# A change to a kernel

A Trainium2 kernel in Tile. Each change is traced through the code before it is run; then its result is given, and at the end why.

## The inputs

From the reference program:

~~~python
D_MODEL = 2048
BATCH = 1
SEQ = 256
DEPTH = 1
GDN_HEADS = 8
GDN_DK = D_MODEL // 16
GDN_DV = D_MODEL // GDN_HEADS
GDN_QK = GDN_HEADS * GDN_DK
GDN_V = GDN_HEADS * GDN_DV
CONV_WIDTH = 4
RET_HEADS = 8
RET_DK = D_MODEL // 16
RET_DV = D_MODEL // RET_HEADS
RET_QK = RET_HEADS * RET_DK
RET_V = RET_HEADS * RET_DV
ROPE_BASE = 10000.0
CHUNK = 64
D_FF = ((8 * D_MODEL // 3 + 255) // 256) * 256
EPS = 1e-6
IN_SPLITS = (2 * GDN_QK + GDN_V, GDN_V, GDN_HEADS, GDN_HEADS,
             RET_QK, RET_QK, RET_V, RET_V, D_MODEL, D_MODEL)
N_IN = sum(IN_SPLITS)
kernel_name = "hybrid_gdn_retention_gated_merge"
_drawn_inputs = setup_inputs
def setup_inputs(seed: int = 0) -> dict:
    key = jax.random.key(seed)
    ks = jax.random.split(key, 16)
    f32 = jnp.float32
    x = jax.random.normal(ks[0], (BATCH, SEQ, D_MODEL), f32)
    norm1_w = 1.0 + 0.02 * jax.random.normal(ks[1], (DEPTH, D_MODEL), f32)
    w_in = jax.random.normal(ks[2], (DEPTH, D_MODEL, N_IN), f32) * D_MODEL ** -0.5
    conv_w = jax.random.normal(ks[3], (DEPTH, CONV_WIDTH, 2 * GDN_QK + GDN_V), f32) * CONV_WIDTH ** -0.5
    a_log = jnp.log(jax.random.uniform(ks[4], (DEPTH, GDN_HEADS), f32, 1.0, 16.0))
    dt = jnp.exp(jax.random.uniform(ks[5], (DEPTH, GDN_HEADS), f32, float(np.log(1e-3)), float(np.log(1e-1))))
    dt_bias = dt + jnp.log(-jnp.expm1(-dt))
    gdn_norm_w = 1.0 + 0.02 * jax.random.normal(ks[6], (DEPTH, GDN_DV), f32)
    ret_norm_w = 1.0 + 0.02 * jax.random.normal(ks[7], (DEPTH, RET_V), f32)
    w_out = jax.random.normal(ks[8], (DEPTH, D_MODEL, D_MODEL), f32) * D_MODEL ** -0.5
    norm2_w = 1.0 + 0.02 * jax.random.normal(ks[9], (DEPTH, D_MODEL), f32)
    w_gate = jax.random.normal(ks[10], (DEPTH, D_MODEL, D_FF), f32) * D_MODEL ** -0.5
    w_up = jax.random.normal(ks[11], (DEPTH, D_MODEL, D_FF), f32) * D_MODEL ** -0.5
    w_down = jax.random.normal(ks[12], (DEPTH, D_FF, D_MODEL), f32) * D_FF ** -0.5
    norm_f_w = 1.0 + 0.02 * jax.random.normal(ks[13], (D_MODEL,), f32)
    return {"x": x, "norm1_w": norm1_w, "w_in": w_in, "conv_w": conv_w, "a_log": a_log,
            "dt_bias": dt_bias, "gdn_norm_w": gdn_norm_w, "ret_norm_w": ret_norm_w,
            "w_out": w_out, "norm2_w": norm2_w, "w_gate": w_gate, "w_up": w_up,
            "w_down": w_down, "norm_f_w": norm_f_w}
def setup_inputs(seed=0):
    import zlib
    import numpy as np
    out = dict(_drawn_inputs(seed))
    spreads = {}
    factors = {'norm1_w': 3.097,
     'gdn_norm_w': 26.863,
     'ret_norm_w': 26.787,
     'norm2_w': 12.971,
     'norm_f_w': 7.703}
    for name, (base, spread) in spreads.items():
        noise = np.random.default_rng([zlib.crc32(name.encode()), seed]).standard_normal(out[name].shape)
        drawn = base * np.exp(spread * noise) if base else spread * noise
        out[name] = __import__('jax').numpy.asarray(drawn.astype(out[name].dtype))
    for name, factor in factors.items():
        out[name] = (out[name] * factor).astype(out[name].dtype)
    return out
~~~

## The kernel

This version passes the check below. Parts that the changes do not touch are left out, as marked.

~~~python
from contextlib import ExitStack
import concourse.bass as bass
import concourse.tile as tile
from concourse import mybir
from concourse._compat import with_exitstack
F32 = mybir.dt.float32
F32R = mybir.dt.float32r
AF = mybir.ActivationFunctionType
ALU = mybir.AluOpType
P = 128
D = 2048
KT = D // P
S = 256
NC = S // P
EPS = 1e-6
# ... lines 16 to 18 left out
NWARM = 10
HOLD, SUMS_AT = 2, 14
EARLY = 28
Q2 = 2
SQ = 4
W_AT0, W_AT, W_TR0, W_TR = 6, 1, 5, 1
PAUSE_M, PAUSE_P = 2, 2
SP_BEFORE, SP_AFTER = 2, 1
SBLK = [(), (2, 3), (2, 3), (3,)]
SPOS = [(), ((7, 7), (16, 8)), ((6, 9), (15, 9)), ((10, 14),)]
SIDE = [(b, i) for b in range(NBLK) for i in SBLK[b]]
# ... lines 30 to 41 stand in the diff
C_MK = C_IC + 32
C_COS = C_MK + 5 * 32
C_SIN = C_COS + S
C_END = C_SIN + S
@with_exitstack
def kernel_body(
    ctx: ExitStack, tc: tile.TileContext,
    xT, wab, wqk, wtm, wsm, wout, wgate, wup, wst, wdown,
    w1, w2, wf, convw, alog, dtb, gnw, rnw, cst, dmat, out,
):
    nc = tc.nc
    V, A_, PE, G = nc.vector, nc.scalar, nc.tensor, nc.gpsimd
    PSUM = bass.MemoryType.PSUM
    con = ctx.enter_context(tc.tile_pool(name="con", bufs=1))
    wts = ctx.enter_context(tc.tile_pool(name="wts", bufs=2))
    act = ctx.enter_context(tc.tile_pool(name="act", bufs=1))
    pp = ctx.enter_context(tc.tile_pool(name="pp", bufs=2, space=PSUM))
    mx = ctx.enter_context(tc.tile_pool(name="mx", bufs=2, space=PSUM))
    sp = ctx.enter_context(tc.tile_pool(name="sp", bufs=4, space=PSUM))
    turns_of = {"unit": 0, "mix": 0}
    sp_free = []
    def ps_sums(name):
        return sp.tile([P, 512], F32, tag="sp", name=name)
# ... lines 65 to 70 left out
    def ps_mix(name):
        if first[0] and unit[0] < EARLY:
            return ps_turn("mix", [("mx", mx), ("pp", pp)], name)
        return ps_turn("mix", [("mx", mx), ("sp", sp)] if sums_away() else [("mx", mx)], name)
    def ps_unit(name):
# ... lines 76 to 80 left out
    def find_free():
        pair = [u[1] == PAIR for u in units]
        sp_free[:] = [not any(pair[max(0, i - SP_AFTER):i + SP_BEFORE]) for i in range(len(units))]
        busy = [i for i, p in enumerate(pair) if p]
        for i in busy:
            if i + 1 < len(units) and any(pair[i + 1:i + 8]):
                for k in range(i, i + 8):
                    sp_free[min(k, len(units) - 1)] = False
    units = []
    loaded = []
    events = {}
    done = [0]
# ... lines 93 to 95 left out
    def wtile(tag, name, dt=F32R):
        bufs = WBUFS[tag]
        if tag in more:
            pool, n = more[tag]
            n[0] += 1
            if n[0] % (bufs + 1) == 0:
                return pool.tile([P, 2048], dt, tag=tag, name=f"{tag}_{name}")
        return wts.tile([P, 2048], dt, tag=tag, name=f"{tag}_{name}", bufs=bufs)
    fetched = []
    def fetch_next(pieces=1):
        i = len(fetched)
        src, n, name, _ = units[i]
        raw = wtile("raw", name, F32)
        fetched.append(raw)
        if n == PAIR:
            fetch_pair(src, raw)
# ... lines 112 to 118 stand in the diff
    split_ins = {}
    def split_part(i, r):
        _, n, name, _ = units[i]
        if len(parts) == i:
            parts.append((wtile("hi", name), wtile("lo", name)))
        hi, lo = parts[i]
        w = fetched[i][:, 256:2048] if n == PAIR else fetched[i]
        ia = A_.activation(hi[:, r], w[:, r], AF.Copy)
        iv = V.tensor_tensor(out=lo[:, r], in0=w[:, r], in1=hi[:, r].bitcast(F32), op=ALU.subtract)
        split_ins[i] = ia.ins, iv.ins
    def load_next(pieces=1):
# ... lines 130 to 132 left out
        if len(parts) == i:
            split_part(i, slice(0, 1792 if units[i][1] == PAIR else units[i][1]))
        loaded.append(parts[i])
    def fetch_pair(src, raw):
        rv = raw.rearrange("p (s n) -> p s n", s=8)
        nc.sync.dma_start(raw[:, 0:1024], src)
        V.tensor_tensor(out=rv[:, 4:6], in0=rv[:, 0:1].to_broadcast([P, 2, 256]), in1=rv[:, 1:3], op=ALU.subtract)
        V.tensor_tensor(out=rv[:, 6], in0=rv[:, 2], in1=rv[:, 4], op=ALU.subtract)
        V.tensor_tensor(out=rv[:, 7], in0=rv[:, 3], in1=rv[:, 6], op=ALU.subtract)
    def after(n, fn):
        events.setdefault(done[0] + n, []).append(fn)
    def chain(gen):
        def step():
            try:
                next(gen)
            except StopIteration:
                return
            after(1, step)
        step()
    def run_units(upto=None):
        while unit[0] < (len(units) if upto is None else upto):
            i = unit[0]
            ahead = i + 1 + (AHEAD if first[0] else AHEAD2)
            while len(fetched) < min(len(units), ahead + FETCH):
                fetch_next()
            while len(loaded) < min(len(units), ahead):
                load_next()
            hi, lo = loaded[i]
            loaded[i] = fetched[i] = parts[i] = None
            unit[0] += 1
            done[0] += 1 if units[i][1] != PAIR or not first[0] else 0
            units[i][3](hi, lo)
            for fn in events.pop(done[0], []):
                fn()
    def flush():
        while events:
            done[0] += 1
            for fn in events.pop(done[0], []):
                fn()
    def feature_major(src, nk, ah, al, name, evac):
        o = []
        def begin():
            o.append(ps_unit(f"ps_{name}")[:, :S])
        def products(hi, lo, k0, k1):
            for k in range(k0, k1):
                PE.matmul(o[0], hi[:, k * P:(k + 1) * P], ah[:, k, :], start=(k == 0), stop=False)
                PE.matmul(o[0], hi[:, k * P:(k + 1) * P], al[:, k, :], start=False, stop=False)
            for k in range(k0, k1):
                PE.matmul(o[0], lo[:, k * P:(k + 1) * P], ah[:, k, :], start=False, stop=(k == nk - 1))
        def compute(hi, lo):
            begin()
            g = nk if unit[0] != 3 or not first[0] else nk // Q2
            for k in range(0, nk, g):
                products(hi, lo, k, k + g)
            evac(o[0])
        compute.steps = begin, products, lambda: evac(o[0])
        units.append((src, nk * P, name, compute))
    def start_pair(before):
        c = [units[i][3].steps for i in range(2)]
        for i in range(2):
            fetched.append(wtile("raw", units[i][2], F32))
            parts.append((wtile("hi", units[i][2]), wtile("lo", units[i][2])))
            loaded.append(parts[i])
        for q in range(4):
            before(q)
            r = slice(512 * q, 512 * q + 512)
            for i in range(2):
                nc.sync.dma_start(fetched[i][:, r], units[i][0][:, r])
                split_part(i, r)
        def both(*_):
            for begin, _, _ in c:
# ... lines 204 to 207 left out
            for _, _, end in c:
                end()
        w = parts[:2]
        units[0] = units[0][:3] + (lambda hi, lo: None,)
        units[1] = units[1][:3] + (both,)
    def token_major(src, uh, ul, name, evac, bank):
        pst = []
        def part(kg):
            def compute(hi, lo):
                if kg == 0:
                    pst.extend(bank(f"ps_{name}_{c}") for c in range(NC))
                for c in range(NC):
                    for j in range(4):
                        k = kg * 4 + j
                        w = hi[:, j * 512:(j + 1) * 512]
                        PE.matmul(pst[c], uh[:, k, c * P:(c + 1) * P], w, start=(k == 0), stop=False)
                        PE.matmul(pst[c], ul[:, k, c * P:(c + 1) * P], w, start=False, stop=False)
                for c in range(NC):
                    for j in range(4):
                        k = kg * 4 + j
                        PE.matmul(pst[c], uh[:, k, c * P:(c + 1) * P], lo[:, j * 512:(j + 1) * 512],
                                  start=False, stop=(k == KT - 1))
                if kg == 3:
                    evac(pst)
# ... lines 232 to 237 stand in the diff
        def lhs(h):
            def a(j, k, c):
                return (ah if h else al)[:, 2 * j + k, c * P:(c + 1) * P]
            def m(j, i):
                return (sh if h else sl)[:, j, i]
            return (
                (lambda j: a(j, 0, 0), 0, 2, 0),
                (lambda j: a(j, 1, 0), 2, 0, 0),
                (lambda j: a(j, 1, 1), 6, 1, 0),
                (lambda j: m(j, 0), 3, 3, 0),
                (lambda j: m(j, 1), 5, 0, 1),
# ... lines 249 to 251 left out
        def part(j):
            def compute(hi, lo):
                if j == 0:
                    T.extend(ps_sums(f"pst_{name}_{i}") for i in range(4))
                for w, h in ((hi, True), (hi, False), (lo, True)):
                    for op, slot, bank, half in lhs(h):
                        PE.matmul(T[bank][:, half * S:(half + 1) * S], op(j), w[:, slot * 256:(slot + 1) * 256],
                                  start=(j == 0 and w is hi and h and half == 0),
                                  stop=(j == KT // 2 - 1 and w is lo), skip_group_check=True)
                if j == KT // 2 - 1:
                    if before:
                        before()
                    finish()
            return compute
        def two(t):
            return t.rearrange("p (a b) -> p a b", a=2)
        def finish():
            Z, s1 = zt(name)
            A_.activation(s1, T[2][:, 0:S], AF.Copy)
            V.tensor_tensor(out=Z[:, 0:2], in0=two(T[0]), in1=s1.unsqueeze(1).to_broadcast([P, 2, S]), op=ALU.add)
            V.tensor_tensor(out=Z[:, 2], in0=T[2][:, S:], in1=Z[:, 1], op=ALU.add)
            V.tensor_tensor(out=Z[:, 3:5], in0=T[3][:, 0:S].unsqueeze(1).to_broadcast([P, 2, S]), in1=Z[:, 1:3],
                            op=ALU.add)
            V.tensor_tensor(out=Z[:, 2:4], in0=two(T[1]), in1=Z[:, 2:4], op=ALU.add)
            then((Z[:, 0:4:3], Z[:, 2:5:2]))
        return [(src[j], PAIR, f"{name}_{j}", part(j)) for j in range(KT // 2)]
    def token_sums(hw, sm, shq, slq):
        A = hw.rearrange("p (a b) t -> p a b t", a=2)
        a11, a21, a12, a22 = A[:, :, 0, 0:P], A[:, :, 0, P:S], A[:, :, 1, 0:P], A[:, :, 1, P:S]
        V.tensor_tensor(out=sm[:, :, 0], in0=a21, in1=a22, op=ALU.add)
        V.tensor_tensor(out=sm[:, :, 2], in0=a21, in1=a11, op=ALU.subtract)
        V.tensor_tensor(out=sm[:, :, 1], in0=sm[:, :, 0], in1=a11, op=ALU.subtract)
        V.tensor_tensor(out=sm[:, :, 3], in0=a12, in1=sm[:, :, 1], op=ALU.subtract)
        def fl4(t):
            return t.rearrange("p a b t -> p (a b t)")
        A_.activation(fl4(shq), fl4(sm), AF.Copy)
        V.tensor_tensor(out=fl4(slq), in0=fl4(sm), in1=fl4(shq).bitcast(F32), op=ALU.subtract)
    def spread(main, other, lead=1, tail=0):
        out, k = [], 0
        span = max(len(main) - lead - tail, 1)
        for i, u in enumerate(main):
            out.append(u)
            upto = min(len(other), max(0, (i + 1 - lead) * len(other) // span)) if i + 1 > lead else 0
            while k < upto:
                out.append(other[k])
                k += 1
        return out + other[k:]
    w1s = con.tile([P, KT], F32, name="w1s")
    cs = con.tile([P, C_END], F32, name="cs")
    ident = cs[:, C_ID:C_ID + P]
    uincl = cs[:, C_U:C_U + P]
    lstr = cs[:, C_L:C_L + P]
    ones = con.tile([P, P], F32, name="ones")
    V.memset(ones, 1.0)
    wz = wts.tile([P, 2048], F32R, tag="lo", name="wz", bufs=WBUFS["lo"])
# ... lines 307 to 311 left out
    mhalf = con.tile([P, 16], F32, name="mhalf")
# ... lines 313 to 315 left out
    def rms_scale(ss, r, name):
        t = con.tile([P, NC], F32, tag="rms_t", name=f"rms_{name}")
        V.tensor_scalar(out=t, in0=ss, scalar1=1.0 / D, scalar2=EPS, op0=ALU.mult, op1=ALU.add)
        G.tensor_tensor(out=r, in0=t, in1=mhalf[:, :NC], op=ALU.pow)
        pb = ps_mix(f"rb_{name}")
        dg = con.tile([P, NC, P], F32, tag="rms_d", name=f"dg_{name}")
        for c in range(NC):
            V.tensor_scalar(out=dg[:, c], in0=ident, scalar1=r[:, c:c + 1], scalar2=None, op0=ALU.mult)
            PE.matmul(pb[:, c * P:(c + 1) * P], ones, dg[:, c], start=True, stop=True)
        return pb
    uh = act.tile([P, KT, S], F32R, tag="a0", name="uh")
    ul = act.tile([P, KT, S], F32R, tag="a1", name="ul")
    xs = act.tile([P, KT, S], F32, tag="a2", name="xs")
    xq = act.tile([P, KT, S], F32, tag="a3", name="xq")
# ... lines 330 to 332 left out
    def t1(name, n=S):
        return mixp.tile([P, 260], F32, tag="t1", name=name, bufs=T1B)[:, :n]
    def t2(name):
        return mixp.tile([P, 512], F32, tag="t2", name=name, bufs=T2B)
    def mt(shape, tag, name, dt=F32):
        return mixp.tile(shape, dt, tag=tag, name=name)
# ... lines 339 to 350 left out
    def z_tiles(name):
        return mt([P, 5, S], "Z", f"Z_{name}"), t1(f"s1_{name}")
    def flat(t):
        return t.rearrange("p a b -> p (a b)")
    def v4(ps, n=P):
        return ps[:, :4 * n].rearrange("p (a b) -> p a b", a=4)
    def cb4(off, n):
        return cs[:, off:off + n].unsqueeze(1).to_broadcast([P, 4, n])
    def conv_unit(b, i, name, dst, then):
        def evac(o):
            if done[0] <= HOLD + 1:
                after(HOLD + 1 - done[0], lambda: finish(o))
            else:
                finish(o)
        def finish(o):
            cb = t1(f"cb_{name}", S + 3)
            G.memset(cb[:, 0:3], 0.0)
            V.tensor_tensor(out=cb[:, 3:], in0=o, in1=rstd_b, op=ALU.mult)
            cv = t1(f"cv_{name}")
            w = cvw[:, b * 8 + i]
            A_.activation(cv, cb[:, 0:S], AF.Copy, scale=w[:, 0:1])
            for j in range(1, 4):
                V.scalar_tensor_tensor(out=cv, in0=cb[:, j:j + S], scalar=w[:, j:j + 1], in1=cv,
                                       op0=ALU.mult, op1=ALU.add)
            sg = t1(f"sg_{name}")
            A_.activation(sg, cv, AF.Sigmoid)
            d = dst()
            V.tensor_tensor(out=d, in0=cv, in1=sg, op=ALU.mult)
            then(d)
# ... lines 380 to 385 left out
    class Merged:
        def __init__(self, part):
            self.part = part
        def __getitem__(self, r):
            _, k, t = r
            return mm[k // (KT // 2)][:, self.part, k % (KT // 2), t]
# ... lines 392 to 399 left out
    def sums_of_u():
        mm["ush"] = act.tile([P, KT // 2, 4, P], F32R, tag="a3", name="ush")
        for q in range(4):
            sa, sv = split_ins[unit[0]]
            with tc.issue_after(sa), tc.issue_after(sv):
                hw = mt([P, 5, S], "Z", f"hw_{q}")[:, 0:4]
                for j in range(4):
                    A_.activation(hw[:, j], xs[:, 4 * q + j], AF.Copy, scale=w1s[:, 4 * q + j:4 * q + j + 1])
                sm = mt([P, NC, 512], "oa", f"sm_{q}").rearrange("p a (b t) -> p a b t", b=4)
# ... lines 409 to 411 left out
    class LateSums:
        def __getitem__(self, r):
            return mm["ush"][r]
    def block(b):
        hs = slice(2 * b, 2 * b + 2)
        T = {}
        def norms(kind, src):
# ... lines 419 to 423 left out
            for p in range(4):
                A_.activation(t1(f"jn_{kind}{b}{p}", P), ps[:, p * P:(p + 1) * P], AF.Square,
                              accum_out=s0[:, p // 2, p % 2:p % 2 + 1])
            ss = mt([P, NC, 2], f"ss{kind}", f"sse_{kind}{b}")
# ... lines 428 to 443 left out
        def head_then(nxt=None, wait=1):
            def then(d):
                if nxt:
                    after(wait, nxt)
            return then
        def triangle():
# ... lines 450 to 539 left out
            vs, qT, at = T["vs"], T["q"], T["at"]
            oa = T["oa"] = mt([P, NC, 512], "oa", f"oa_{b}")
            def two(name, lhs, rhs):
                ps = ps_mix(f"{name}_{b}")
                for h in range(2):
                    PE.matmul(ps[:, h * S:(h + 1) * S], lhs(h), rhs(h), start=True, stop=True)
                return ps
# ... lines 547 to 574 left out
            for c in range(NC):
                for h in range(2):
                    jk = t1(f"jk_{b}_{c}_{h}")
# ... lines 578 to 580 left out
            V.tensor_scalar(out=rqs, in0=T["rq"], scalar1=DK ** -0.5, scalar2=None, op0=ALU.mult)
# ... lines 582 to 593 left out
        def attn():
# ... lines 595 to 604 left out
            at = T["at"] = mt([P, 4, P], "at", f"at_{b}")
# ... lines 606 to 609 left out
        def v_then(h, d):
            def then(vt):
                T[f"vt{h}{d}"] = vt
                if d == 1:
                    after(2 if b == 0 and h == 0 else 1, lambda: v_tokens(h))
            return then
        def v_tokens(h):
# ... lines 617 to 622 left out
            for d in range(2):
                for c in range(NC):
                    PE.transpose(out=pv[:, c * S + d * P:c * S + (d + 1) * P], in_=T[f"vt{h}{d}"][:, c * P:(c + 1) * P],
                                 identity=ident)
# ... lines 627 to 629 left out
        def rot_evac(i):
            def evac(o):
                if i == 0:
                    T["rot"] = mt([P, 4, S], "rv", f"rot_{b}")
                ra = t1(f"ra_{b}_{i}")
                rb_ = t1(f"rb_{b}_{i}")
                V.tensor_tensor(out=ra, in0=o, in1=cosr, op=ALU.mult)
                V.tensor_tensor(out=rb_[0:64], in0=o[64:128], in1=sinr[64:128], op=ALU.mult)
                V.tensor_tensor(out=rb_[64:128], in0=o[0:64], in1=sinr[0:64], op=ALU.mult)
                V.tensor_tensor(out=T["rot"][:, i], in0=ra, in1=rb_, op=ALU.add)
                if i == 3:
                    after(1, scores)
# ... lines 642 to 686 left out
        def gate_evac(i, which, silu):
            def evac(pst):
                if which + "_done" not in T:
                    after(1, lambda: evac(pst))
                    return
                left[0] -= 1
                if left[0] == 0 and b == NBLK - 1:
                    with tc.high_priority(offset=100):
                        run(pst)
                else:
                    run(pst)
            def run(pst):
                o = T[which]
                for c in range(NC):
                    sg = halves(t2(f"gs_{b}_{i}_{c}"))
# ... lines 702 to 708 left out
                        mm["last"] = V.tensor_tensor(out=halves(T["oa"][:, c]), in0=halves(T["oa"][:, c]),
                                                     in1=halves(T["ob"][:, c]), op=ALU.add).ins
# ... lines 711 to 718 left out
        def merge(j):
# ... lines 720 to 723 left out
            for i in range(2):
                for c in range(NC):
                    f = (2 * j + i) * P
                    PE.transpose(out=ps[:, i * S + c * P:i * S + (c + 1) * P], in_=oa[:, c, f:f + P],
                                 identity=ident)
            if b // 2 not in mm:
                if j == 0:
                    mm["wait"] = flat(mt([P, 5, S], "Z", "wait"))
                A_.activation(mm["wait"][:, 512 * j:512 * j + 512], ps, AF.Copy)
# ... lines 733 to 747 left out
        sides = []
        evacs = [rv_evac] + [gate_evac(i, *g) for i, g in
                             enumerate((("ob", True), ("ob", False), ("oa", True), ("oa", False)))]
        for i, evac in enumerate(evacs):
# ... lines 752 to 754 left out
            else:
                token_major(wtm[MAIN.index((b, i))], uh, ul, f"t{i}" + n,
                            lambda pst, evac=evac: evac([t.rearrange("p (a b) -> p a b", a=2) for t in pst]),
# ... lines 758 to 760 left out
        else:
            src, m, name, compute = units[start]
            units[start] = src, m, name, lambda hi, lo: (compute(hi, lo), prefetch())
        main = units[start:]
        del units[start:]
        return main, sides
    mains, streams = [], []
    for b in range(NBLK):
        main, sides = block(b)
        for i, side in enumerate(sides):
            streams.append((len(mains) + SPOS[b][i][0], SPOS[b][i][1], side))
        mains += main
    for at, over, side in reversed(streams):
# ... lines 774 to 811 left out
        V.tensor_tensor(out=cosr, in0=cosr, in1=rstd_b, op=ALU.mult)
        V.tensor_tensor(out=sinr, in0=sinr, in1=rstd_b, op=ALU.mult)
    def decay():
        V.tensor_tensor(out=wabs, in0=wabs, in1=w1s.unsqueeze(2).to_broadcast([P, KT, 32]), op=ALU.mult)
        pabT = ps_mix("pabT")
        for k in range(KT):
            r = slice(32 * (k % 4), 32 * (k % 4) + 32)
            PE.matmul(pabT[r, 0:S], wabs[:, k], xs[:, k], start=(k < 4), stop=(k >= KT - 4), skip_group_check=True)
        abT = t1("abT")
        V.tensor_copy(abT, pabT[:, 0:S])
        yield
        pab = ps_mix("pab")
        for c in range(NC):
            PE.matmul(pab[:, c * 16:(c + 1) * 16], abT[:, c * P:(c + 1) * P], cs[:, C_IC:C_IC + 16],
# ... lines 826 to 831 left out
        V.tensor_tensor(out=av, in0=ab[:, :, 8:16], in1=dt8.unsqueeze(1).to_broadcast([P, NC, 8]), op=ALU.add)
        A_.activation(beta, ab[:, :, 0:8], AF.Sigmoid)
# ... lines 834 to 838 left out
        A_.activation(tex, tabs, AF.Exp, scale=-1.0)
        tln = mt([P, NC, 8], "tln", "tln")
        A_.activation(tln, tex, AF.Ln, bias=1.0)
        sp = mt([P, NC, 8], "sp", "sp")
        gt = mt([P, NC, 8], "gt", "gt")
        V.scalar_tensor_tensor(out=sp, in0=av, scalar=0.0, in1=tln, op0=ALU.max, op1=ALU.add)
        V.scalar_tensor_tensor(out=gt, in0=sp, scalar=-1.0, in1=ea.unsqueeze(1).to_broadcast([P, NC, 8]),
                               op0=ALU.mult, op1=ALU.mult)
        gflat = gt.rearrange("p c h -> p (c h)")
        yield
        pe_ = ps_mix("pe")
        PE.matmul(pe_[:, 0:16], uincl, gflat, start=True, stop=True)
        PE.matmul(pe_[:, 16:32], lstr, gflat, start=True, stop=True)
        A_.activation(eg.rearrange("p c h -> p (c h)"), pe_[:, 0:16], AF.Exp)
        A_.activation(el.rearrange("p c h -> p (c h)"), pe_[:, 16:32], AF.Exp)
        V.tensor_scalar(out=neg, in0=eg, scalar1=-1.0, scalar2=None, op0=ALU.mult)
        for b in range(NBLK):
            pd = ps_mix(f"pd_{b}")
            lg = v4(t2(f"lg_{b}"))
            for p in range(4):
                c, h = p // 2, 2 * b + p % 2
                V.tensor_scalar(out=lg[:, p], in0=lstr, scalar1=gt[:, c, h:h + 1], scalar2=None, op0=ALU.mult)
                PE.matmul(pd[:, p * P:(p + 1) * P], lg[:, p], uincl, start=True, stop=True)
            A_.activation(flat(Ei[:, b]), pd, AF.Exp)
            V.tensor_tensor(out=Ei[:, b], in0=Ei[:, b], in1=uincl.unsqueeze(1).to_broadcast([P, 4, P]), op=ALU.mult)
    events.setdefault(SUMS_AT, []).append(lambda: chain(sums_of_u()))
    events.setdefault(HOLD + 1, []).insert(0, lambda: (input_norm(), after(1, lambda: chain(decay()))))
    run_units()
    flush()
    mix.__exit__(None, None, None)
    units.clear()
    loaded.clear()
    fetched.clear()
    parts.clear()
    events.clear()
    done[0] = unit[0] = 0
    first[0] = False
    mh, ml = Merged(0), Merged(1)
# ... lines 877 to 883 stand in the diff
        nc.scalar.dma_start(w2s, w2)
        wfs = ffn.tile([P, KT], F32, name="wfs")
        nc.scalar.dma_start(wfs, wf)
        hh = act.tile([P, KT, S], F32R, tag="a0", name="hh")
# ... lines 888 to 1063 stand in the diff
            load_next()
        run_units(MAN0)
# ... lines 1066 to 1078 stand in the diff
    cst = np.zeros((P, C_END), np.float32)
    cst[:, C_ID:C_ID + P] = np.eye(P)
    cst[:, C_U:C_U + P] = i[:, None] <= i[None, :]
    cst[:, C_L:C_L + P] = i[:, None] > i[None, :]
    r, j = (i % 32)[:, None], np.arange(32)[None, :]
    cst[:, C_IC:C_IC + 32] = r == j
    def level(r, j, s):
        return (r // (2 * s) == j // (2 * s)) & ((r // s) % 2 == 1) & ((j // s) % 2 == 0)
    cst[:, C_MK:C_MK + 32] = level(j, r, 1)
    for lv in range(1, 5):
        cst[:, C_MK + 32 * lv:C_MK + 32 * lv + 32] = level(r, j, 1 << lv)
# ... lines 1090 to 1099 left out
    dm = np.concatenate([dm[:, :P, :], dm[:, P:, P:]], axis=2)
    dm = dm.reshape(NBLK, 2, P, 3 * P).transpose(0, 2, 1, 3)
    return cst, np.ascontiguousarray(dm.astype(np.float32))
def kernel(**inputs):
# ... lines 1104 to 1109 left out
    def cols(w, idx):
        k, n = w.shape[0] // P, w.shape[1] // P
        t = w.reshape(k, P, n, P).transpose(2, 1, 0, 3).reshape(n, P, k * P)
        return t if idx is None else t[idx]
    def pairs(ws):
        t = np.stack(ws, axis=1).reshape(KT // 2, 2, P, len(ws), 2, 256)
        t = np.stack([t[:, i, :, :, j] for i, j in ((0, 1), (0, 0), (1, 1), (1, 0))], axis=3)
        return t.transpose(2, 0, 1, 3, 4).reshape(len(ws), KT // 2, P, 1024)
    def groups(w):
        return pairs([w[:, g * P:g * P + 512] for g in SGRP])
# ... lines 1120 to 1135 left out
    conv = a["conv_w"][0].T.reshape(32, P, 4)[sum(gdn, [])].transpose(1, 0, 2)
    cst, dmat = _constants()
    ops = dict(
        xT=x.T.reshape(KT, P, S).transpose(1, 0, 2), wab=wab, wqk=wqk, wtm=wtm, wsm=wsm,
        wout=cols(a["w_out"][0], None), wgate=cols(a["w_gate"][0], STD), wup=cols(a["w_up"][0], STD),
        wst=np.stack([groups(a["w_gate"][0]), groups(a["w_up"][0])], axis=1),
        wdown=cols(a["w_down"][0], None), w1=vec(a["norm1_w"]), w2=vec(a["norm2_w"]), wf=vec(a["norm_f_w"]),
# ... lines 1143 to 1147 left out
    for name, v in ops.items():
        v = np.ascontiguousarray(v)
        arrays[f"in_{name}_dram"] = v
        args.append(nc.dram_tensor(f"in_{name}_dram", v.shape, mybir.dt.from_np(v.dtype), kind="ExternalInput").ap())
    args.append(nc.dram_tensor("out_0_dram", (P, KT, S), F32, kind="ExternalOutput").ap())
# ... lines 1153 to 1156 left out
    return np.ascontiguousarray(o.transpose(2, 1, 0).reshape(1, S, D)).astype(f32, copy=False)
~~~

## The check

Each version is built for the chip and then run in the instruction-level simulator with its race detector on. The run must end, and the outputs must be finite and agree with the reference within bounds. A version can fail by a data race, a semaphore race, a deadlock, NaN or inf, wrong values, a read of memory that it has not written, or a refusal by the build. The simulator fills memory that was never written with NaN and refuses most reads of bytes that still belong to an earlier tile. Tile gives a tile its slot at its first write; tiles of one tag take their slots in the order in which the code first writes them, while other ready work may be reordered; a deadlock over slots is found when the kernel is built.

## Change 1, to the kernel above

~~~diff
--- before.py
+++ after.py
@@ -30,12 +30,15 @@
 MAIN = [(b, i) for b in range(NBLK) for i in range(5) if i not in SBLK[b]]
 MAN0 = 30
 DLY, STEP = 1, 2
-PARTS = [(0, 11, 0), (11, 22, 1), (22, 33, 1), (33, 44, 2)]
-FPOS = [(14, 20), (36, 19), (57, 18), (79, 22)]
-STD = [f for k0, k1, n in PARTS for f in range(k0 + 4 * n, k1)]
-SGRP = [k0 + 4 * g for k0, _, n in PARTS for g in range(n)]
+PARTS = [(0, 3), (3, 6), (6, 9), (9, 11)]
+PLAIN = [0, 2, 5, 8]
+NGRP = 11
+STD = [4 * g + i for g in PLAIN for i in range(4)]
+SGRP = [4 * g for g in range(NGRP) if g not in PLAIN]
+ROW = [(("group", 0), [1]), (("group", 2), [3]), (("down", 0), [4]), (("group", 5), [6]), (("down", 1), [7]),
+       (("group", 8), [9]), (("down", 2), [10]), (("down", 3), [])]
 WBUFS = dict(raw=3, hi=2, lo=2)
-T1B, T2B, F1B = 6, 2, 4
+T1B, T2B = 6, 2
 AHEAD, AHEAD2, FETCH = 1, 2, 1
 C_ID, C_U, C_L = 0, 128, 256
 C_IC = 384
@@ -112,7 +115,10 @@
             return
         for q in range(pieces):
             r = slice(q * n // pieces, (q + 1) * n // pieces)
-            nc.sync.dma_start(raw[:, r], src[:, r])
+            if len(src.shape) == 3:
+                nc.sync.dma_start(raw[:, :n].rearrange("p (f n) -> p f n", f=4), src)
+            else:
+                nc.sync.dma_start(raw[:, r], src[:, r])
             if pieces > 1:
                 split_part(i, r)
     parts = []
@@ -232,6 +238,35 @@
             return compute
         for kg in range(4):
             units.append((src[kg], 2048, f"{name}_{kg}", part(kg)))
+    def token_major_tiles(src, operand, groups, name, evac, bank, by_chunk=False):
+        pst = []
+        def part(i, g):
+            def compute(hi, lo):
+                uh, ul = operand(g)
+                last = i == len(groups) - 1
+                if i == 0:
+                    pst.extend(bank(f"ps_{name}_{c}") for c in range(NC))
+                def products(c, w, x, start, stop):
+                    w = w.rearrange("p (f k n) -> p k f n", f=4, k=4)
+                    for k in range(4):
+                        for q, u in enumerate(x):
+                            PE.matmul(pst[c], u[:, k, c * P:(c + 1) * P], w[:, k],
+                                      start=(start and k == 0 and q == 0), stop=(stop and k == 3))
+                for c in range(NC):
+                    products(c, hi, (uh, ul), i == 0, False)
+                    if by_chunk and last:
+                        products(c, lo, (uh,), False, True)
+                        evac(c, pst[c])
+                if by_chunk and last:
+                    return
+                for c in range(NC):
+                    products(c, lo, (uh,), False, last)
+                if last:
+                    for c in range(NC):
+                        evac(c, pst[c])
+            return compute
+        for i, g in enumerate(groups):
+            units.append((src(g).rearrange("f p n -> p f n"), 2048, f"{name}_{i}", part(i, g)))
     def strassen(src, x, zt, name, then, before=None):
         ah, al, sh, sl = x
         T = []
@@ -877,7 +912,7 @@
     with tc.tile_pool(name="ffn", bufs=1) as ffn:
         for tag in WBUFS:
             more[tag] = ffn, [0]
-        hT = ffn.tile([P, KT, S], F32, name="hT")
+        hT = ffn.tile([P, 24, S], F32, tag="f", name="hT")
         for q in range(2):
             nc.scalar.dma_start(hT[:, 8 * q:8 * q + 8], xT[:, 8 * q:8 * q + 8])
         w2s = ffn.tile([P, KT], F32, name="w2s")
@@ -888,176 +923,161 @@
         hl = act.tile([P, KT, S], F32R, tag="a1", name="hl")
         sh = act.tile([P, KT // 2, 4, P], F32R, tag="a2", name="sh")
         sl = act.tile([P, KT // 2, 4, P], F32R, tag="a3", name="sl")
-        rb2 = ffn.tile([P, S], F32, name="rb2")
+        y = ffn.tile([P, NC, D], F32, name="y")
         rt2 = ffn.tile([P, NC], F32, name="rt2")
-        accs = [ffn.tile([P, S], F32, tag="acc", name="acc0")]
-        def t1(name):
-            return ffn.tile([P, S], F32, tag="t1", name=name, bufs=F1B)
-        squares = []
-        def add_square(acc, src, f, name):
-            if f == 0:
-                A_.activation(acc, src, AF.Square)
-                return
-            s2 = t1(f"s2_{name}")
-            A_.activation(s2, src, AF.Square)
-            if f < KT - 1:
-                V.tensor_tensor(out=acc, in0=acc, in1=s2, op=ALU.add)
-            else:
-                squares[:] = [acc, s2]
-        def token_squares(name):
-            ps = ps_mix(f"ss_{name}")
-            for i, sq in enumerate(squares):
-                for c in range(NC):
-                    PE.matmul(ps[:, c:c + 1], sq[:, c * P:(c + 1) * P], ones[:, 0:1], start=(i + c == 0), stop=(i == 1),
-                              skip_group_check=True)
-            return ps[:, :NC]
-        def norm2():
-            ss = token_squares("n2")
-            def finish():
-                V.tensor_copy(rb2, rms_scale(ss, rt2, "n2")[:, :S])
-            events.setdefault(done[0] + 1, []).insert(0, finish)
+        sq = [ffn.tile([P, NC, 4], F32, name=f"sq{i}") for i in range(2)]
+        def two(t):
+            return t.rearrange("p (a b) -> p a b", a=2)
+        def square(i, c, q, src):
+            junk = ffn.tile([P, 512], F32, tag="jk", name=f"jk{i}_{c}_{q}")
+            A_.activation(junk, src, AF.Square, accum_out=sq[i][:, c, q:q + 1])
+        def rstd(i, r, cs_):
+            n = f"{i}_{cs_.start}"
+            w = cs_.stop - cs_.start
+            t = ffn.tile([P, NC], F32, tag="rq", name=f"rq{n}", bufs=2)[:, :w]
+            V.tensor_reduce(out=t, in_=sq[i][:, cs_], axis=mybir.AxisListType.X, op=ALU.add)
+            V.tensor_scalar(out=t, in0=t, scalar1=1.0 / D, scalar2=EPS, op0=ALU.mult, op1=ALU.add)
+            G.tensor_tensor(out=r[:, cs_], in0=t, in1=mhalf[:, :w], op=ALU.pow)
         def wo_evac(f):
             def evac(o):
                 V.tensor_tensor(out=hT[:, f], in0=o, in1=hT[:, f], op=ALU.add)
                 A_.activation(hh[:, f], hT[:, f], AF.Copy, scale=w2s[:, f:f + 1])
                 V.scalar_tensor_tensor(out=hl[:, f], in0=hT[:, f], scalar=w2s[:, f:f + 1], in1=hh[:, f].bitcast(F32),
                                        op0=ALU.mult, op1=ALU.subtract)
-                add_square(accs[0], hT[:, f], f, f"wo{f}")
-                if f == KT - 1:
-                    after(1, norm2)
-                    after(1, lambda: chain(sums_of_h()))
+                if f % 4 == 3:
+                    after(1, lambda: turn_h(f // 4))
+                    after(2 if f == KT - 1 else 1, lambda: sums_of_h(f // 4))
             return evac
-        def sums_of_h():
-            for q in range(4):
-                hw = ffn.tile([P, 5, S], F32, tag="Z", name=f"hw{q}")[:, 0:4]
+        def turn_h(q):
+            for c in range(NC):
+                ps = ps_mix(f"py_{q}_{c}")
                 for j in range(4):
-                    A_.activation(hw[:, j], hT[:, 4 * q + j], AF.Copy, scale=w2s[:, 4 * q + j:4 * q + j + 1])
-                sm = ffn.tile([P, 2, 4, P], F32, tag="sg", name=f"sm{q}", bufs=2)
-                r = slice(2 * q, 2 * q + 2)
-                token_sums(hw, sm, sh[:, r], sl[:, r])
-                yield
+                    PE.transpose(out=ps[:, j * P:(j + 1) * P], in_=hT[:, 4 * q + j, c * P:(c + 1) * P], identity=ident)
+                A_.activation(y[:, c, 512 * q:512 * q + 512], ps, AF.Copy)
+                square(0, c, q, ps)
+            if q == 3:
+                after(1, lambda: rstd(0, rt2, slice(0, NC)))
+        def sums_of_h(q):
+            hw = ffn.tile([P, 5, S], F32, tag="Z", name=f"hw{q}")[:, 0:4]
+            for j in range(4):
+                A_.activation(hw[:, j], hT[:, 4 * q + j], AF.Copy, scale=w2s[:, 4 * q + j:4 * q + j + 1])
+            sm = ffn.tile([P, 2, 4, P], F32, tag="sg", name=f"sm{q}", bufs=2)
+            r = slice(2 * q, 2 * q + 2)
+            token_sums(hw, sm, sh[:, r], sl[:, r])
         def z_tiles(name):
-            return ffn.tile([P, 5, S], F32, tag="Z", name=f"Z_{name}"), t1(f"s1_{name}")
+            return ffn.tile([P, 5, S], F32, tag="Z", name=f"Z_{name}"), \
+                ffn.tile([P, S], F32, tag="s1", name=f"s1_{name}")
         fhl = {}
-        downs, turns = [0], []
+        downs, turns, turned = [0], [], []
+        part_of = {g: pi for pi, (g0, g1) in enumerate(PARTS) for g in range(g0, g1)}
+        last = len(PARTS) - 1
         def get_f(pi):
             if pi not in fhl:
-                k0, k1, _ = PARTS[pi]
-                fhl[pi] = [ffn.tile([P, k1 - k0, S], F32R, tag=t, name=f"{t}{pi}") for t in ("fh", "fl")]
+                if pi == last:
+                    t = act.tile([P, 16, S], F32R, tag="a3", name=f"f{pi}")
+                else:
+                    t = ffn.tile([P, 24, S], F32R, tag="f", name=f"f{pi}")
+                n = 4 * (PARTS[pi][1] - PARTS[pi][0])
+                fhl[pi] = t[:, :n], t[:, n:2 * n]
             return fhl[pi]
-        def strassen_group(pi, g):
+        def may_turn(g):
+            pi = part_of[g]
+            return sides_left[0] == 0 if pi == last else downs[0] >= pi
+        def run_turns():
+            for g, fn in list(turns):
+                if may_turn(g):
+                    turns.remove((g, fn))
+                    after(1, fn)
+        def group(g):
             H = {}
-            def gate_then(Z):
-                sg = H["sg"] = ffn.tile([P, 4, S], F32, tag="sg", name=f"sg_g{g}", bufs=2)
-                def one(c):
-                    v = sg[:, 2 * c:2 * c + 2]
-                    A_.activation(v, Z[c], AF.Sigmoid, scale=rt2[:, c:c + 1])
-                    V.scalar_tensor_tensor(out=v, in0=Z[c], scalar=rt2[:, c:c + 1], in1=v, op0=ALU.mult, op1=ALU.mult)
-                for c in range(NC):
-                    after(c * STEP, lambda c=c: one(c))
-            def up_then(Z):
-                sg = H["sg"]
-                def one(c):
-                    v = sg[:, 2 * c:2 * c + 2]
-                    V.scalar_tensor_tensor(out=v, in0=Z[c], scalar=rt2[:, c:c + 1], in1=v, op0=ALU.mult, op1=ALU.mult)
-                def end():
-                    if downs[0] >= pi:
-                        turn()
+            def gate(c, z):
+                if c == 0:
+                    H["sg"] = ffn.tile([P, 4, S], F32, tag="sg", name=f"sg_g{g}", bufs=2)
+                v = H["sg"][:, 2 * c:2 * c + 2]
+                A_.activation(v, z, AF.Sigmoid, scale=rt2[:, c:c + 1])
+                V.scalar_tensor_tensor(out=v, in0=z, scalar=rt2[:, c:c + 1], in1=v, op0=ALU.mult, op1=ALU.mult)
+            def up(c, z):
+                v = H["sg"][:, 2 * c:2 * c + 2]
+                V.scalar_tensor_tensor(out=v, in0=z, scalar=rt2[:, c:c + 1], in1=v, op0=ALU.mult, op1=ALU.mult)
+                if c == NC - 1:
+                    if may_turn(g):
+                        after(1, turn)
                     else:
-                        turns.append(turn)
-                for c in range(NC):
-                    after(c * STEP, lambda c=c: one(c))
-                after(1 + STEP, end)
+                        turns.append((g, turn))
             def turn():
-                fh, fl = get_f(pi)
+                fh, fl = get_f(part_of[g])
+                sg = H["sg"].rearrange("p a b -> p (a b)")
                 for m in range(2):
                     ps = ps_unit(f"ptr_g{g}_{m}")
                     for i in range(2):
                         f = (2 * m + i) * P
                         for c in range(NC):
                             PE.transpose(out=ps[:, i * S + c * P:i * S + (c + 1) * P],
-                                         in_=flat(H["sg"][:, 2 * c:2 * c + 2])[:, f:f + P], identity=ident)
-                    j = g - PARTS[pi][0] + 2 * m
+                                         in_=sg[:, 2 * c * S + f:2 * c * S + f + P], identity=ident)
+                    j = 4 * (g - PARTS[part_of[g]][0]) + 2 * m
                     A_.activation(flat(fh[:, j:j + 2]), ps, AF.Copy)
                     V.tensor_tensor(out=flat(fl[:, j:j + 2]), in0=ps, in1=flat(fh[:, j:j + 2]).bitcast(F32),
                                     op=ALU.subtract)
-            x, i = (hh, hl, sh, sl), SGRP.index(g)
-            return (strassen(wst[i, 0], x, z_tiles, f"sg{g}", gate_then) +
-                    strassen(wst[i, 1], x, z_tiles, f"su{g}", up_then))
-        pend = {}
-        def gate_ev(f):
-            def run(o):
-                gs = pend[f] = t1(f"gs{f}")
-                V.tensor_tensor(out=gs, in0=o, in1=rb2, op=ALU.mult)
-                sg = t1(f"sg{f}")
-                A_.activation(sg, gs, AF.Sigmoid)
-                V.tensor_tensor(out=gs, in0=gs, in1=sg, op=ALU.mult)
-            return lambda o: after(DLY, lambda: run(o))
-        def up_ev(pi, f):
-            def run(o):
-                fh, fl = get_f(pi)
-                j = f - PARTS[pi][0]
-                us = t1(f"us{f}")
-                V.tensor_tensor(out=us, in0=o, in1=rb2, op=ALU.mult)
-                V.tensor_tensor(out=us, in0=us, in1=pend.pop(f), op=ALU.mult)
-                A_.activation(fh[:, j], us, AF.Copy)
-                V.tensor_tensor(out=fl[:, j], in0=us, in1=fh[:, j].bitcast(F32), op=ALU.subtract)
-            return lambda o: after(0 if f == PARTS[pi][1] - 1 else DLY, lambda: run(o))
-        def down_ev(pi, f):
-            last = pi == len(PARTS) - 1
-            def run(o):
-                V.tensor_tensor(out=hT[:, f], in0=o, in1=hT[:, f], op=ALU.add)
-                if last:
-                    if f == 0:
-                        accs.append(ffn.tile([P, S], F32, tag="acc", name="acc1"))
-                    add_square(accs[1], hT[:, f], f, f"wd{f}")
-                    A_.activation(hT[:, f], hT[:, f], AF.Copy, scale=wfs[:, f:f + 1])
-                if f == KT - 1:
-                    downs[0] += 1
-                    for fn in turns:
-                        after(1, fn)
-                    turns.clear()
-            return lambda o: after(0 if last and f == KT - 1 else DLY, lambda: run(o))
+                turned.append(g)
+            return gate, up
+        def plain_group(g):
+            i = 4 * PLAIN.index(g)
+            for w, n, fn in zip((wgate, wup), "gu", group(g)):
+                token_major_tiles(lambda q, w=w: w[i:i + 4, :, 512 * q:512 * q + 512],
+                                  lambda q: (hh[:, 4 * q:4 * q + 4], hl[:, 4 * q:4 * q + 4]), range(4), f"w{n}{g}",
+                                  lambda c, ps, fn=fn: after(1 + c, lambda: fn(c, two(ps))), ps_unit)
+        sides_left = [0]
+        def strassen_group(g):
+            def then(fn, up):
+                def run(Z):
+                    for c in range(NC):
+                        after(c * STEP, lambda c=c: fn(c, Z[c]))
+                    if up:
+                        sides_left[0] -= 1
+                        run_turns()
+                return run
+            sides_left[0] += 1
+            i, (gate, up) = SGRP.index(4 * g), group(g)
+            return (strassen(wst[i, 0], (hh, hl, sh, sl), z_tiles, f"sg{g}", then(gate, False)) +
+                    strassen(wst[i, 1], (hh, hl, sh, sl), z_tiles, f"su{g}", then(up, True)))
+        def down(pi):
+            g0, g1 = PARTS[pi]
+            def operand(g):
+                assert g in turned, (g, turned)
+                return tuple(t[:, 4 * (g - g0):4 * (g - g0) + 4] for t in fhl[pi])
+            def evac(q):
+                def add(c, ps):
+                    v = y[:, c, 512 * q:512 * q + 512]
+                    V.tensor_tensor(out=v, in0=ps, in1=v, op=ALU.add)
+                    if pi == last:
+                        square(1, c, q, v)
+                def fn(c, ps):
+                    if pi == last and q == 3:
+                        add(c, ps)
+                        rstd(1, rtf, slice(c, c + 1))
+                        V.tensor_scalar(out=dgf[:, c], in0=ident, scalar1=rtf[:, c:c + 1], scalar2=None, op0=ALU.mult)
+                        return
+                    after(1 + c, lambda: add(c, ps))
+                    if q == 3 and c == NC - 1:
+                        downs[0] += 1
+                        run_turns()
+                return fn
+            for q in range(4):
+                token_major_tiles(lambda g, q=q: wdown[4 * q:4 * q + 4, :, 512 * g:512 * g + 512], operand,
+                                  range(g0, g1), f"wd{pi}_{q}", evac(q), ps_unit, by_chunk=(pi == last and q == 3))
         def listed(make):
             n = len(units)
             make()
             got = units[n:]
             del units[n:]
             return got
+        rtf = ffn.tile([P, NC], F32, name="rtf")
+        dgf = ffn.tile([P, NC, P], F32, name="dgf")
         for f in range(KT):
             feature_major(wout[f], KT, mh, ml, f"wo{f}", wo_evac(f))
-        def plain(pi):
-            k0, k1, n = PARTS[pi]
-            for f in range(k0 + 4 * n, k1):
-                i = STD.index(f)
-                feature_major(wgate[i], KT, hh, hl, f"wg{f}", gate_ev(f))
-                feature_major(wup[i], KT, hh, hl, f"wu{f}", up_ev(pi, f))
-        def down(pi):
-            k0, k1, _ = PARTS[pi]
-            for f in range(KT):
-                def late(f=f):
-                    n = len(units)
-                    feature_major(wdown[f, :, k0 * P:k1 * P], k1 - k0, Late(pi, 0), Late(pi, 1), f"wd{pi}_{f}",
-                                  down_ev(pi, f))
-                late()
-        class Late:
-            def __init__(self, pi, i):
-                self.pi, self.i = pi, i
-            def __getitem__(self, r):
-                return fhl[self.pi][self.i][r]
-        def strassen_groups(pi):
-            k0, _, n = PARTS[pi]
-            return [strassen_group(pi, k0 + 4 * g) for g in range(n)]
-        mains = []
-        for pi in range(len(PARTS)):
-            if pi > 0:
-                mains += listed(lambda: down(pi - 1))
-            mains += listed(lambda: plain(pi))
-        sides = sum((strassen_groups(pi) for pi in range(len(PARTS))), [])
-        for (at, over), side in reversed(list(zip(FPOS, sides))):
-            mains[at:at + over] = spread(mains[at:at + over], side, 0, 0)
-        units.extend(mains)
-        down(len(PARTS) - 1)
+        for (kind, n), sides in ROW:
+            main = listed(lambda: (plain_group if kind == "group" else down)(n))
+            units.extend(spread(main, sum((strassen_group(g) for g in sides), []), 0, 3 if NGRP - 1 in sides else 0))
         find_free()
         load_next()
         with tc.issue_after(mm["last"]):
@@ -1066,13 +1086,17 @@
         with tc.manual_schedule(engines={nc.vector.engine}):
             run_units()
             flush()
-        rtf = ffn.tile([P, NC], F32, name="rtf")
-        pb = rms_scale(token_squares("nf"), rtf, "nf")
-        for q in range(8):
-            r = slice(2 * q, 2 * q + 2)
-            V.tensor_tensor(out=hT[:, r], in0=hT[:, r], in1=pb[:, :S].unsqueeze(1).to_broadcast([P, 2, S]),
-                            op=ALU.mult)
-            nc.sync.dma_start(out[:, r], hT[:, r])
+            oT = act.tile([P, KT, S], F32, tag="a2", name="oT")
+            for c in range(NC):
+                for q in range(4):
+                    ps = ps_sums(f"po_{c}_{q}")
+                    for j in range(4):
+                        f = 4 * q + j
+                        PE.matmul(ps[:, j * P:(j + 1) * P], y[:, c, f * P:(f + 1) * P], dgf[:, c], start=True, stop=True)
+                    V.tensor_tensor(out=oT[:, 4 * q:4 * q + 4, c * P:(c + 1) * P], in0=v4(ps),
+                                    in1=wfs[:, 4 * q:4 * q + 4].unsqueeze(2).to_broadcast([P, 4, P]), op=ALU.mult)
+                    nc.sync.dma_start(out[:, 4 * q:4 * q + 4, c * P:(c + 1) * P],
+                                      oT[:, 4 * q:4 * q + 4, c * P:(c + 1) * P])
 def _constants():
     import numpy as np
     i = np.arange(P)
~~~

### Trace

1. The diff, hunk by hunk.
- Constants: `PARTS` becomes four ranges over 11 groups; `PLAIN = [0, 2, 5, 8]`; `ROW` gives the unit order; `F1B` goes.
- `fetch_next`: a 3-D `src` is loaded into `raw` through a view `f=4`.
- `token_major_tiles`: new, two PSUM banks per call, operands by group.
- `hT` becomes `[P, 24, S]` under tag `f`, shared with `fhl` parts 0 to 2.
- `rb2`, `acc` and the `t1` tiles go; `y`, `sq`, `jk`, `rq`, `s1`, `rtf`, `dgf` come.
- `wo_evac`: `turn_h` and `sums_of_h` now run per four features instead of after `f == KT - 1`.
- Groups, downs and turns rewritten; part 3 uses act tag `a3`.
- Tail: `oT` in act tag `a2`, matmuls against `dgf`, eight stores.

2. `fetch_next`. `wgate[i:i + 4, :, 512q:512q+512]` rearranged is `[P, 4, 512]`, and the destination `raw[:, :2048]` with f=4 is `[P, 4, 512]`. The shapes agree. `w.rearrange("p (f k n) -> p k f n", f=4, k=4)` gives n=128 and `w[:, k]` is `[P, 4, 128]`, so 512 columns, one bank. This closes.

3. `start` in `token_major_tiles`: only for i=0, k=0 and q=0, on a 512-wide bank per c. The `stop` comes with the lo products. Each c has its own tile, so one group's start does not clear the other's bits.

4. Are groups turned before `assert g in turned`? Row 2 ends main 7 (unit N), sides N+1 and N+2. Group 2's `up` for c=1 runs at N+2 and its turn at N+3, after down 0's first unit (g=0). The units for g=1 and g=2 come later. In row 7, tail 3 gives span 9, so side 16 follows main index 8 at N; group 9 turns at N+1, group 10 at N+3, and down 3 starts at N+4. The assert holds.

5. Tag `sg`, bufs=2. Groups 0 and 1 are live in row 1, then 2 and 3, 3 and 4, 4 and 5 (3 is turned one unit after down 0), 5 and 6, 6 and 7, 8 and 9, 9 and 10. At no gate is a third live.

6. PSUM banks for a turn in the middle of an open plain group: group 1 turns in row 2 while group 2's two banks accumulate. Which pools `ps_unit` draws on is in lines left out, so this stays undecided.

7. Tag `f`: `hT`'s last readers are `turn_h(3)` and `sums_of_h(3)`, one and two units after wout 15, and group 0 is turned more than 20 units later. Part 1's first write follows down 0 through `downs[0] >= pi`. Part 3 in `a3` waits for `sides_left[0] == 0`, after the last matmul on `sl`. These close.

8. The moved write to `sh` and `sl`. Before, `if f == KT - 1: ... after(1, lambda: chain(sums_of_h()))`: their first write came after all wout units. Now `if f % 4 == 3` with `after(2 if f == KT - 1 else 1, lambda: sums_of_h(f // 4))`: for f=3 it runs after unit 4 of 16. `token_sums` writes `sh[:, 0:2]` by `A_.activation(fl4(shq), ...)` and `sl[:, 0:2]` by `V.tensor_tensor(out=fl4(slq), ...)`. Those are act tags `a2` and `a3`, bufs=1. Who holds these slots while wout runs?

9. The wout operands are `mh, ml = Merged(0), Merged(1)`, reading `mm[k // (KT // 2)][:, self.part, k % (KT // 2), t]`. So `mm[0]` and `mm[1]` each carry 2 parts × 8 × 256 × 4 bytes = 16384 bytes, 32768 together. Every wout unit reads both, up to f=15. Their allocation is in lines left out, but the space can be counted for the version that passes.

10. Space per partition, passing version: `wts` (3+2+2) × 8192 = 57344; act a0 to a3 4 × 16384 = 65536; ffn extra weights 3 × 8192 = 24576; ffn hT 16384, rb2 1024, acc 1024, t1 4096, Z 5120, sg 8192, fh and fl 11264 each, in sum 58368. Total 205824 bytes. The Trainium skill's SBUF page puts about 208 KiB in use, which leaves about 7,000, and `cs` alone takes 1088 × 4 = 4352. No 32768 bytes fit outside a0 to a3, nor even one 16384. The `mix` pool has been closed by `mix.__exit__`. So both tiles live in act tags.

11. Which tags? `hh` (a0) and `hl` (a1) are written in `wo_evac(0)`, in the old version as well, while wout 1 to 15 still read `mm`. Had `mm` held a0 or a1, the old code's writes to `hh` or `hl` would have had to wait for wout 15. So `mm[0]` and `mm[1]` likely hold a2 and a3, which fits the old delay of `sums_of_h` to the end.

12. Follow the new order. At `sums_of_h(0)`, the ACT write to `sh` needs its slot, released only after wout 15's matmuls. The Vector write to `sl` needs `sh` (`in1` is `shq`) and a3. Could Vector step over it? `with tc.manual_schedule(engines={nc.vector.engine})` surrounds `run_units()` from MAN0 = 30 on, but wout units are 0 to 15, started by `run_units(MAN0)` outside it. Step 12's question must therefore be put for the ordinary scheduler.

13. Outside the manual order, the blocked ops may be passed by later ready work. But what else do they hold? `hw` uses tag Z with bufs=1: `hw1` needs `hw0`, whose readers write `sm`, not `sh`, so it is freed. `sm` uses tag `sg`, bufs=2, and is read by the blocked `shq` activation and `slq` subtraction. sm0 and sm1 stay held; sm2's write waits, hw2 stays held, hw3 waits. None of these feeds the wout evacuation directly. So a scheduler that passes over every blocked op could reach wout 15, release `mm`, then proceed.

14. Is such passing ensured? Tile's scheduling works on a priority heap with slot allocation from the free pool "or emit wait conditions". If a wait is placed on ACT or Vector for the first write of `sh`, everything behind it on that in-order queue waits: `hT`/`hh`/`hl` evacuations stop, the unit banks stay full, PE cannot reach wout 15, and `mm` is never released. The printed rule says other ready work may be reordered, so the cycle is not forced by tag order alone. No tag's order closes a cycle: Z, sg, a2, a3 all end at wout 15.

15. Space after the change: ffn f 24576, y 16384, Z 5120, sg 8192, jk 2048, s1 1024, dgf 1024 = 58368, the same as before, plus `sq` and `rq` of about 128 bytes. The slack beside the `con` tiles is not counted.

16. Tail: `oT` takes a2 after `sh`'s last read. `rstd(1, rtf, ...)` for c=0 reads `sq[1][:, 0]` with q=0 to 2 added earlier and q=3 just added. c=1 at q=2 is added two units on, while q=3 has two units, and its end falls in the second one's compute, before that event list. The order: q=2's last unit N schedules c=1 at N+2; q=3's second unit is N+2, and `rstd` for c=1 is called inside its compute, before `events.pop(done[0])`. So `sq[1][:, 1, 2:3]` is read before it is written: `V.tensor_reduce(... in_=sq[1][:, cs_])` with c=1 takes a never-written column, and `y[:, 1, 1024:1536]` gets its add and square afterwards.

17. Recheck of step 16: part 3 is (9, 11), so `range(9, 11)` gives two units per q, and `("down", 3)` has no sides between them. `add` is put at `after(1 + c)` = N+2 for c=1. `done[0] += 1` comes before `units[i][3](hi, lo)`, events after it. The count stands. `sq` is allocated once by `ffn.tile` with no memset, and `square(1, 1, 2, ...)` is its only writer.

18. Weighing. Step 16 is certain on every schedule, as trace order fixes the read before the write: the reduction over `sq[1][:, 1]` meets a column no instruction has written. The slot wait of steps 8 to 14 would come earlier, at the build, but it rests on unseen allocations and on the scheduler not passing blocked work. The forecast is a read of unwritten memory, with a deadlock over a2/a3 as the rival.

Verdict before the run: it reads memory that it has not written, or goes out of bounds (chance of passing: 6 in 100).

### Result

The version read memory that it had not written, or went out of bounds.

~~~text
RuntimeError: Attempt to read data for sbuf tensor sq1_8325 (id: 916) accessed memory that's potentially conflicting with
  - jk_3_0_1_8009 (line 369, id: 871)
~~~

## Trying a fix

Step 16 found it. In the message, `sq1_8325` (id 916) is `sq[1]`, whose column for c=1, q=2 nothing has yet written; `jk_3_0_1_8009` (line 369, id 871) is the block-3 `jk_` tile, likely the earlier holder of those bytes.

~~~diff
--- before.py
+++ after.py
@@ -1058,5 +1058,5 @@
                         V.tensor_scalar(out=dgf[:, c], in0=ident, scalar1=rtf[:, c:c + 1], scalar2=None, op0=ALU.mult)
                         return
-                    after(1 + c, lambda: add(c, ps))
+                    after(1 if pi == last else 1 + c, lambda: add(c, ps))
                     if q == 3 and c == NC - 1:
                         downs[0] += 1
~~~

With q=2 ending at unit N, both chunks are now added and squared in the events of N+1, before the compute of N+2 calls `rstd` for either chunk. No tile is added, and the q=2 banks are released no later than before. The remaining risk is a fault that this read hid, in the tail through `dgf` and `oT` or in the values; the layouts recounted there agree. Chance of passing: 88 in 100.

The patched version passed the check.

The run reports no read of unwritten bytes any more, and the outputs agree; the patched version was not run on a chip. The patch cures the fault. It gives up the one-unit stagger between the two chunks' adds in `down(3)`, for q=0 and q=1 too, though only q=2 needed it. The forecast's claim about layouts shows no recount, but the passing outputs bear it out.

## Why change 1 failed

A deferred write protects a read only if its event list is popped before the read is issued. `run_units` raises `done[0]`, calls the unit's compute and pops the events last, so a reduction called inside a compute sees what that compute has already written and what earlier units' event lists wrote, but nothing from its own unit's event list. Before the change, `token_squares("nf")` ran after `run_units()` and `flush()`, when no event was left.

A chip would be harmed: the reduction would take leftover bytes for one of four partial sums of squares. `rtf[:, 1]`, `dgf[:, 1]` and the second token chunk of the output would be wrong. This follows from the code's order; not run on a chip.

The trace in hindsight. The forecast was right, and step 16 decided it with the N+2 count, rechecked in step 17. The sums of step 10 hold: `C_MK` is 384+32=416, `C_COS` 576, `C_SIN` 832 and `C_END` 1088, so `cs` takes 4352 bytes, and fh and fl take 11 × 256 × 4 = 11264 each. Steps 9 to 14 rest on left-out lines for where `mm` lives. The runs settle the doubt about a build deadlock over `a2`/`a3`: the failing version was built and ran as far as this read, and the patched version keeps the early `sums_of_h` and passed. Step 6's left-out bank choice hid no fault either. Step 5 errs in naming groups 4 and 5 as live together: if group 4's last unit is L, it is turned at L+3, while group 5's gate first writes its `sg` tile at L+11; the step's conclusion that no third is live still holds. Step 1 lists `rtf` among the new tiles, but it only moved up from the tail.

To carry over. When evacuations are deferred by a count of units and a final reduction is called at once inside a unit's compute, count, for each chunk, whether every deferred write that the reduction reads falls in a strictly earlier unit's event list.
